# A change to a kernel

A Trainium2 kernel in raw Bass. Each change is traced through the code before it is run; then its result is given, and at the end why.

## The inputs

From the reference program:

~~~python
D_MODEL = 1024
BATCH = 1
SEQ = 512
DEPTH = 2
DEC_BATCH = 8
DEC_SEQ = 1
PAST_LEN = 2048
PAGE_SIZE = 128
MIX_HALF = D_MODEL // 2
SC_WIDTH = MIX_HALF
SC_K = 3
GLA_HEADS = 4
GLA_DV = MIX_HALF // GLA_HEADS
GLA_DK = GLA_DV // 2
GLA_RANK = 16
GLA_TAU = 16.0
GLA_CHUNK = 16
FOX_HEADS = 8
FOX_HD = MIX_HALF // FOX_HEADS
Q_BLOCK = 128
FOX_BIAS_LO = 3.0
FOX_BIAS_HI = 12.0
CF_WIDTH = MIX_HALF
CF_K = 31
D_FF = ((8 * D_MODEL + 3 * 256 - 1) // (3 * 256)) * 256
DN_ALPHA = (2 * DEPTH) ** 0.25
DN_BETA = (8 * DEPTH) ** -0.25
EPS = 1e-5
AB_SPLITS = (SC_WIDTH, SC_WIDTH, SC_WIDTH, GLA_HEADS * GLA_DK, GLA_HEADS * GLA_DK, GLA_HEADS * GLA_DV, GLA_HEADS * GLA_DV, GLA_RANK)
CD_SPLITS = (FOX_HEADS * FOX_HD, FOX_HEADS * FOX_HD, FOX_HEADS * FOX_HD, FOX_HEADS, CF_WIDTH, CF_WIDTH)
F32 = jnp.float32
kernel_name = 'hybrid_conv_gla_fox_conformer_step'
~~~

The reference program's inputs, by name, type and shape:

~~~text
x_prompt: float32 [1, 512, 1024]
x_sample: float32 [8, 1, 1024]
state_conv_a: float32 [8, 2, 512]
state_gla: float32 [8, 4, 64, 128]
cache_k: float32 [160, 128, 8, 64]
cache_v: float32 [160, 128, 8, 64]
cache_logf: float32 [160, 128, 8]
state_conv_d: float32 [8, 30, 512]
page_table: int32 [8, 16]
ab_w_in: float32 [1024, 3088]
ab_conv_w: float32 [3, 512]
gla_w_gate2: float32 [16, 256]
gla_b_gate: float32 [256]
gla_norm_g: float32 [128]
ab_w_out: float32 [1024, 1024]
cd_w_in: float32 [1024, 2568]
fox_b_f: float32 [8]
cf_conv_w: float32 [31, 512]
cf_conv_b: float32 [512]
cf_ln_g: float32 [512]
cf_ln_b: float32 [512]
cd_w_out: float32 [1024, 1024]
ffn_w_in: float32 [2, 1024, 5632]
ffn_w_out: float32 [2, 2816, 1024]
ln_g: float32 [2, 2, 1024]
ln_b: float32 [2, 2, 1024]
~~~

## The kernel

This version passes the check below. Parts that the changes do not touch are left out, as marked.

~~~python
from contextlib import ExitStack
import numpy as np
import concourse.bass as bass
from concourse import mybir
F32 = mybir.dt.float32
F32R = mybir.dt.float32r
BF16 = mybir.dt.bfloat16
I32 = mybir.dt.int32
ALU = mybir.AluOpType
ACT = mybir.ActivationFunctionType
AX = mybir.AxisListType.X
P = 128
D = 1024
KD = D // P
TP = 512
TS = 8
T = TP + TS
HT = T // 2
# ... lines 19 to 39 left out
TILES_CD = 20
AB_V, AB_Q, AB_K, AB_CG, AB_HV, AB_BG, AB_G = 0, 4, 6, 8, 12, 16, 20
CD_Q, CD_K, CD_V, CD_GATE, CD_A = 0, 4, 8, 12, 16
CD_GROUPS = (CD_Q, CD_GATE, CD_A, CD_K, CD_V)
STEPS = 16
TAPS_BESIDE = {(2, 1): 3, (2, 2): 4, (2, 3): 4, (3, 0): 2, (3, 1): 2, (3, 2): 2, (3, 3): 6,
# ... lines 46 to 51 stand in the diff
for _name, _w in _PARAMS:
    PARAM_AT[_name] = _n
    _n += _w
PARAM_COLS = _n
CONST_AT = {"ident": 0, "ones": 128, "later": 256, "scan": 384, "pick": 896, "causal": 904, "rows": 1032, "batch": 1038}
CONST_COLS = 904 + 128 + 6 + 4
IMASK_COLS = LEVELS * 64 + 128
def bass_hybrid_step(nc, A, O):
    with ExitStack() as ctx:
# ... lines 61 to 65 left out
        TB = T * 4
# ... lines 67 to 92 left out
        rstd = keep("rstd", [P, T])
# ... lines 94 to 101 left out
        small_c = keep("small_c", [P, 64])
        small_d = keep("small_d", [P, 64])
        tiny = keep("tiny", [P, 16])
# ... lines 105 to 107 left out
        eps_c = keep("eps_c", [P, 1])
# ... lines 109 to 111 left out
        ident = con[:, 0:128]
        ones = con[:, 128:256]
# ... lines 114 to 122 left out
        gate_t = keep("gate_t", [P, T])
        hid_t = keep("hid_t", [P, T])
        assert base + small[0] <= nc.sbuf_usable_end, (base + small[0], nc.sbuf_usable_end)
        sq = at("sq", [P, KD, T], o_z + 12 * TB)
# ... lines 127 to 153 left out
        pj2 = at("pj2", [P, TILES_CD, T], o_z)
# ... lines 155 to 162 left out
        squares_d = at("squares_d", [P, 4, T], o_z + CD_A * TB)
# ... lines 164 to 187 left out
        ps = ctx.enter_context(nc.psum_tensor("ps", [P, 8, 512], F32))
# ... lines 189 to 198 left out
        acc_free = [sem(f"acc_free{i}") for i in range(2)]
# ... lines 200 to 205 left out
        ln_added = sem("ln_added")
        ln_middle = sem("ln_middle")
        ln_squared = sem("ln_squared")
        ln_sum = sem("ln_sum")
        ln_centered = sem("ln_centered")
        ln_sq = sem("ln_sq")
        ln_var = sem("ln_var")
        ln_veps = sem("ln_veps")
        ln_std = sem("ln_std")
        ln_scaled = sem("ln_scaled")
        ln_out = sem("ln_out")
        ln_sq_added = sem("ln_sq_added")
# ... lines 218 to 246 left out
        s_ready, neg_max, exp_done, p_ready, p_turned, pt_copied, pv_done, o_evac = (
            sem(n) for n in ("s_ready", "neg_max", "exp_done", "p_ready", "p_turned", "pt_copied", "pv_done", "o_evac"))
# ... lines 249 to 257 left out
        m_part, m_rows, r_ready, past_copied, l_copied = (
            sem(n) for n in ("m_part", "m_rows", "r_ready", "past_copied", "l_copied"))
        cv_mean, cv_centered, cv_sq, cv_var, cv_taken, cv_std, cv_scaled, cv_out = (
            sem(n) for n in ("cv_mean", "cv_centered", "cv_sq", "cv_var", "cv_taken", "cv_std", "cv_scaled", "cv_out"))
        block = ctx.enter_context(nc.Block())
        PH = {}
# ... lines 264 to 270 left out
        def halves(ap):
            return ap.rearrange("p (h n) -> p h n", h=2)
        @block.sync
        def _(sp):
# ... lines 275 to 277 left out
            def weight_slot(name, i, j, first=False):
                if not first:
                    sp.wait_ge(w_rest, PH[name][0] + 4 * i + j + 1 - RAW)
# ... lines 281 to 346 left out
            sp.wait_ge(slot_used, SPLIT + PH["cd_in"][0] + TILES_CD)
# ... lines 348 to 363 left out
        def _(act):
            own = [0]
            def link(ins):
                own[0] += 1
                ins.then_inc(act_own, 1)
                act.wait_ge(act_own, own[0])
# ... lines 370 to 413 left out
            def scaled_and_rounded(name, idx, i, j):
# ... lines 415 to 418 left out
                act.wait_ge(acc_free[m % 2], (t + m) // 2 + 2)
# ... lines 420 to 434 left out
            def halves_before_ln(name, idx, inside=None):
                s, _, t, _ = PH[name]
                at = PARAM_AT["ln_gb"] + 16 * LN_OF[idx]
                def of_tile(m):
                    act.wait_ge(acc_free[m % 2], (t + KD + m) // 2 + 2)
# ... lines 440 to 457 left out
            def squares(idx, part):
                for k in range(4 * part, 4 * part + 4):
                    act.wait_ge(ln_centered, LN_BASE[idx] + k + 1)
                    nc.scalar.activation(sq[:, k, :], x[:, k, :], ACT.Square).then_inc(ln_sq, 1)
            def deviation(idx):
                act.wait_ge(ln_var, LN_OF[idx] + 1)
                nc.scalar.activation(halves(rstd[:]), ps[:, 4:6, 0:HT], ACT.Sqrt, bias=eps_c[:, 0:1], scale=1.0 / D)\
                    .then_inc(ln_std, 1)
            def scaled_row(idx, k):
                at = PARAM_AT["ln_gb"] + 16 * LN_OF[idx] + 2 * k
                act.wait_ge(ln_scaled, LN_BASE[idx] + k + 1)
                nc.scalar.activation(x[:, k, :], x[:, k, :], ACT.Identity, bias=par[:, at + 1:at + 2],
                                     scale=par[:, at:at + 1]).then_inc(ln_out, 1)
            def squares_of(idx):
                base = LN_BASE[idx]
                def after_tile(m):
                    for i in CENTERED_AT.get(m, ()):
                        act.wait_ge(ln_centered, base + i + 1)
                        if i >= 2:
                            act.wait_ge(ln_added, i - 1)
                        nc.scalar.activation((gate_t if i == 0 else hid_t)[:], x[:, CENTERED[i], :], ACT.Square).then_inc(ln_sq, 1)
                return after_tile
            def product_and_squares(name, idx):
                after_tile = squares_of(idx)
                product(name, lambda i, j: after_tile(2 * i + j // 2) if j % 2 == 1 else None, peeled=2)
            def normalise_last(idx):
# ... lines 484 to 490 stand in the diff
                m0 = 0 if name == "f0_in" else 22
                def gate(m, first=False):
                    t = gate_0 if first else gate_t
                    at = 2 if first else 0
                    act.wait_ge(gate_scaled, m0 + m + 1)
                    nc.scalar.activation(t[:], t[:], ACT.Silu, bias=wgb[:, at, 1:2]).then_inc(gate_ready, 1)
                def hidden(m, first=False):
                    act.wait_ge(hid_ready, m0 + m + 2)
                    nc.scalar.activation(hh[:, bass.ds(m, 1), :].rearrange("p o n -> p (o n)"), (up_0 if first else hid_t)[:], ACT.Copy)\
# ... lines 500 to 550 left out
            def linear_attention(i):
                if i == 0:
                    act.wait_ge(z_sum, 1)
                    for t in range(2):
                        last = nc.scalar.activation(halves(zpre[:, t, :]), ps[:, 4 + 2 * t:6 + 2 * t, 0:HT], ACT.Identity,
                                                    bias=par[:, PARAM_AT["b_gate"] + t:PARAM_AT["b_gate"] + t + 1])
# ... lines 557 to 559 left out
                    nc.scalar.activation(zexp[:], zexp[:], ACT.Ln, bias=1.0).then_inc(z_log, 1)
                elif i == 1:
# ... lines 562 to 566 left out
                    nc.scalar.activation(tiny[:].rearrange("p (a b) -> p a b", a=2), loga[:, :, TP:T], ACT.Exp).then_inc(sam_decay, 1)
# ... lines 568 to 571 left out
                elif i == 5:
                    for j in range(2):
                        act.wait_ge(acc_free[j], TILES_AB // 2 + 1)
# ... lines 575 to 605 left out
            def outputs_of(two):
# ... lines 607 to 613 left out
                cols = slice(256 * two, 256 * two + 256)
                nc.scalar.activation(rms_sq[:, :, cols], gla_o[:, :, cols], ACT.Square).then_inc(rms_squared, 1)
# ... lines 616 to 619 left out
            def heads_beside(j):
                if j == 0:
                    outputs_of(0)
                elif j == 1:
                    outputs_of(1)
                    act.wait_ge(token_sum, 1)
                    nc.scalar.activation(rms_sq[:, :, TP:T], ps[:, 4, 32:32 + 4 * TS].rearrange("p (h b) -> p h b", h=4),
                                         ACT.Sqrt, bias=eps_c[:, 0:1], scale=1.0 / P).then_inc(rms_std, 1)
# ... lines 628 to 636 left out
            def forget_logits(h):
                act.wait_ge(f_sum, 2 * h + 2)
                nc.scalar.activation(frow[0][:, HT * h:HT * h + HT], ps[:, 4, 0:HT], ACT.Identity,
                                     bias=par_of("b_f", 1)).then_inc(f_read, 1)
# ... lines 641 to 643 left out
            def forget_gates():
# ... lines 645 to 647 left out
                nc.scalar.activation(frow[2][:], frow[1][:], ACT.Ln, bias=1.0).then_inc(f_log, 1)
            def shifted(i, j, done, func=ACT.Identity):
                act.wait_ge(cd_scaled, done + 1)
                dst = pj2[:, CD_GROUPS[i] + j, :]
                nc.scalar.activation(dst, dst, func, bias=wgb[:, 4 * i + j, 1:2]).then_inc(cd_done, 1)
# ... lines 653 to 685 left out
                        forget_gates()
            product("cd_in", tile=at_slot, head=(4, at_slot))
            cached_exps(0)
            def value_tokens(c):
# ... lines 690 to 696 stand in the diff
                for h2 in range(2):
                    last = nc.scalar.activation(prob[:, b, h2, 0:w], ps[:, h2, 0:w], ACT.Exp, bias=tiny[:, 2 * b + h2:2 * b + h2 + 1],
# ... lines 699 to 712 stand in the diff
                nc.scalar.activation(prob_t[:, n % 2, :, 0:w], ps[:, 2:4, 0:w], ACT.Copy).then_inc(pt_copied, 1)
            def conv_squares(h):
                if h == 0:
                    act.wait_ge(conv_sent, 16)
                act.wait_ge(cv_centered, h + 1)
                nc.scalar.activation(squares_d[:, :, HT * h:HT * h + HT], pj2[:, CD_GATE:CD_GATE + 4, HT * h:HT * h + HT], ACT.Square)\
                    .then_inc(cv_sq, 1)
            def conv_deviation():
                act.wait_ge(cv_taken, 2)
                nc.scalar.activation(rstd[:], rstd[:], ACT.Sqrt, bias=eps_c[:, 0:1]).then_inc(cv_std, 1)
            def conv_out():
                g, b = par_of("cf_g", 4), par_of("cf_lb", 4)
                for k in range(4):
                    act.wait_ge(cv_scaled, k + 1)
                    nc.scalar.activation(pj2[:, CD_GATE + k, :], pj2[:, CD_GATE + k, :], ACT.Silu,
                                         bias=b[:, k:k + 1], scale=g[:, k:k + 1]).then_inc(cv_out, 1)
            value_tokens(0)
            value_tokens(1)
# ... lines 731 to 747 stand in the diff
            def conv_norm(j):
                if j == 0:
                    conv_deviation()
                elif j == 1:
                    conv_out()
                elif j == 2:
                    for k in range(4):
                        act.wait_ge(cv_out, k + 1)
                        split_rows(conv_hi, pj2[:, CD_GATE + k, :], k)
            halves_before_ln("cd_out", 3, conv_norm)
            act.wait_ge(out_sent, 16 * OUT_CD)
            gated("f1_in", 3)
            product_and_squares("f1_out", 4)
            normalise_last(4)
        @block.gpsimd
        def _(pool):
# ... lines 764 to 817 left out
            def squares_added(name, idx):
                base = LN_BASE[idx]
                def after_tile(m):
                    for i in CENTERED_AT.get(m, ()):
                        if 1 <= i < KD - 1:
                            pool.wait_ge(ln_sq, base + i + 1)
                            if i > 1:
                                pool.wait_ge(ln_added, i - 1)
                            nc.gpsimd.tensor_tensor(gate_t[:], gate_t[:], hid_t[:], ALU.add).then_inc(ln_added, 1)
                product(name, lambda i, j: after_tile(2 * i + j // 2) if j % 2 == 1 else None, peeled=2)
            nc.gpsimd.memset(eps_c[:], EPS).then_inc(setup, 1)
# ... lines 829 to 879 left out
            nc.gpsimd.tensor_tensor(pj2[:, U:U + 4, TP:T], prod_d[:, :, :, 0], par_of("cf_b", 4)[:, :, None].to_broadcast([P, 4, TS]),
                                    ALU.add).then_inc(d_sampled, 1)
# ... lines 882 to 885 left out
            pool.dma_start(O["kt"], pj2[:, CD_K:CD_K + 4, :]).then_inc(out_sent, 16)
            pool.dma_start(O["vt"], pj2[:, CD_V:CD_V + 4, :]).then_inc(out_sent, 16)
# ... lines 888 to 895 left out
        def _(pe):
# ... lines 897 to 903 left out
            cd_rows = (rows_of(fox_hi) + rows_of(conv_hi), rows_of(fox_lo) + rows_of(conv_lo))
# ... lines 905 to 910 left out
            def product(name, split=None, idx=None, ln=None, rows=x_rows, order=range(KD), behind_tile=None, behind_body=None,
# ... lines 912 to 915 left out
                def body(i, first_slots=False, behind=None):
                    for j in range(4):
# ... lines 918 to 923 left out
                        if name in BLOCKS:
                            par2, tile, first, lastk = j // 2, t // 2 + i, j % 2 == 0, j % 2 == 1
                            if first:
                                pe.wait_ge(acc_free[par2], tile + 1)
# ... lines 928 to 933 left out
                        else:
                            pe.wait_ge(acc_free[j % 2], t // 2 + i * 2 + j // 2 + 1)
                            out = [ps[:, 2 * (j % 2) + h, 0:end - HT if h else HT] for h in range(2)]
                            for nth, k in enumerate(order):
                                if first_weights and k == 4:
                                    pe.wait_ge(w_first_lo, 2)
                                if first_slots and j == 0:
                                    if ln is not None and k == 0:
                                        pe.wait_ge(gb_split, LN_OF[ln] + 1)
# ... lines 943 to 980 left out
            def product_halves(name, split, rows, first, behind=None):
                s, _, t, _ = PH[name]
                hi, lo = rows
                for half in range(2):
                    for j in range(4):
                        pe.wait_ge(w_rest, s + 4 * half + j + 1)
                        for t2 in range(2):
                            m = KD * half + 2 * j + t2
                            pe.wait_ge(acc_free[t2], (t + m) // 2 + 1)
                            out = [ps[:, 2 * t2 + h, 0:HT] for h in range(2)]
                            for k in range(4):
                                if j == 0 and t2 == 0:
                                    pe.wait_ge(x_split, split + 4 * half + k + 1)
                                mm = three(out, j % 2, 4 * (first ^ half) + k, 4 * t2 + k, hi, lo, k == 0, k == 3)
                            mm.then_inc(slot_used if t2 else half_done, 1)
                            if half == 0 and behind:
                                behind(2 * j + t2)
            def mean_sums(idx):
                j = LN_OF[idx]
                pe.wait_ge(ln_part, j + 1)
                for h in range(2):
                    nc.tensor.matmul(ps[:, 6 + h, 0:HT], ones, rstd[:, HT * h:HT * h + HT], start=True, stop=False)
                for h in range(2):
                    mm = nc.tensor.matmul(ps[:, 6 + h, 0:HT], ones, x[:, KD - 1, HT * h:HT * h + HT], start=False, stop=True)
# ... lines 1005 to 1027 stand in the diff
                if l >= 2:
                    pe.wait_ge(lv_kept, l - 1)
                for u in range(GC * 4):
                    h2, hp, c = u % 2, u // 2 % 2, u // 4
# ... lines 1032 to 1048 left out
            def linear_attention(i):
# ... lines 1050 to 1057 left out
                elif i == 1:
                    pe.wait_ge(z_log, 1)
                    for j in range(2):
                        pe.wait_ge(acc_free[j], 2 + 1)
# ... lines 1062 to 1214 left out
            def turn_scores(part):
                pe.wait_ge(ks_copied, part + 1)
                pe.wait_ge(s_ready_all, part)
                for s in range(4):
                    mm = nc.tensor.transpose(ps[:, 6, P * s:P * s + P], score_rows[:, P * s:P * s + P], ident)
# ... lines 1220 to 1226 stand in the diff
                        if b == 1:
                            pe.wait_ge(decay_ready, 1)
                        if b == 5:
# ... lines 1230 to 1237 stand in the diff
                            mm = nc.tensor.matmul(ps[32 * g:32 * g + 32, 5 + 2 * (b // 4), P * s:P * s + P],
                                                  q_wide[:, two, 32 * pair:32 * pair + 32], pages[:, s, g, P * pair:P * pair + P],
                                                  start=first and s == 0 and pair == 0, stop=last and s == 3 and pair == 3)
                    mm.then_inc(pages_free, 1)
                if (i, j) == (1, 1):
                    pe.wait_ge(later_in, 1)
                    pe.wait_ge(ln_centered, LN_BASE[1] + KD)
                    for h in range(2):
# ... lines 1246 to 1248 left out
                        mm = nc.tensor.matmul(out, ones, lf_later[:, 8 * h:8 * h + 8, :].rearrange("p g n -> p (g n)"),
# ... lines 1250 to 1261 left out
            def self_scores():
                pe.wait_ge(self_in, 2)
                nc.tensor.matmul(ps[0:1, 4, 0:64], ones[:, 0:1], small_a[:], start=True, stop=False)
                nc.tensor.matmul(ps[0:1, 4, 0:64], ones[0:8, 0:1], small_b[0:8, :], start=False, stop=True).then_inc(self_sum, 1)
            def maxima_turned(part, bank):
                pe.wait_ge(m_part, part + 1)
                nc.tensor.transpose(ps[0:32, bank, P:2 * P], small_a[:, 32 * part:32 * part + 32], ident).then_inc(m_rows, 1)
            def maxima_cast(part, bank):
                pe.wait_ge(m_diag, part + 1)
                nc.tensor.matmul(ps[:, bank, 256:288], ones[0:32, :], small_b[0:32, 0:32], start=True, stop=True).then_inc(m_cast, 1)
            def cached_sums():
                pe.wait_ge(l_part, 1)
                nc.tensor.matmul(ps[:, 6, 0:64], ones, small_c[:], start=True, stop=True)
                nc.tensor.matmul(ps[:, 6, 64:128], ones[0:1, :], s_all[0:1, :, :, PAGES].rearrange("p b h -> p (b h)"),
                                 start=True, stop=True).then_inc(l_sum, 1)
            product("cd_in", split=3 * KD, ln=1, behind_tile=key_slots)
            def values_turned(c):
                if c == 0:
                    pe.wait_ge(acc_free[1], PH["cd_in"][2] // 2 + 10 + 1)
# ... lines 1281 to 1283 left out
                elif c == 3:
                    pe.wait_ge(v_tok, 2)
                for h in range(4):
# ... lines 1287 to 1293 stand in the diff
                    pe.wait_ge(rows_ready, 1)
                    pe.wait_ge(cd_done, 12)
                else:
                    pe.wait_ge(exp_done, n)
                for h2 in range(2):
                    r0 = 64 * h2
                    nc.tensor.matmul(ps[:, h2, 0:w], pj2[r0:r0 + 64, CD_Q + pair, P * tt:P * tt + P],
                                     pj2[r0:r0 + 64, CD_K + pair, 0:w], start=True, stop=False)
                for h2 in range(2):
                    r0 = 64 * h2 + 32 * (pair % 2)
                    nc.tensor.matmul(ps[:, h2, 0:w], left_rows[r0:r0 + 32, P * tt:P * tt + P],
                                     right_rows[pair // 2][r0:r0 + 32, 0:w], start=False, stop=False)
                for h2 in range(2):
                    mm = nc.tensor.matmul(ps[:, h2, P * tt:w], ident_b[:], causal_b[:], start=False, stop=True)
                mm.then_inc(s_ready, 1)
            def turned(n):
                pe.wait_ge(p_ready, n + 1)
                if n == 0:
                    pe.wait_ge(v_tok, 5)
# ... lines 1313 to 1325 stand in the diff
                        r0 = 64 * h2
                        mm = nc.tensor.matmul(ps[r0:r0 + 64, 4, P * tt:P * tt + P], vtok2[:, c, P * pair + r0:P * pair + r0 + 64],
                                              prob_t[:, n % 2, h2, P * c:P * c + P], start=c == 0, stop=c == tt)
                mm.then_inc(pv_done, 1)
# ... lines 1330 to 1340 left out
            def value_sums(part):
                pe.wait_ge(v_masked, part + 1)
                for pair in range(4):
                    mm = nc.tensor.matmul(ps[:, 5 + 2 * part, 4 * pair:4 * pair + 4], v_rows[:, P * pair:P * pair + P],
                                          batch_of, start=True, stop=True)
                mm.then_inc(pv_all, 1)
            def conv_mean(h):
                if h == 0:
                    pe.wait_ge(d_tap, 4 * CF_TAPS)
# ... lines 1350 to 1367 stand in the diff
            for c in range(4):
                values_turned(c)
            for n in range(STEPS):
                if n < STEPS - 1:
                    scores(n + 1)
                if n == 0:
                    maxima_turned(1, 6)
                elif n == 1:
# ... lines 1376 to 1409 stand in the diff
                                          ident[:, row:row + behind - t], start=True, stop=True)
                mm.then_inc(root_cast, 1)
            product("f1_out", idx=4)
# ... lines 1413 to 1416 left out
        def _(dve):
            own = [0]
            V = nc.vector
            def link(ins):
                own[0] += 1
                ins.then_inc(dve_own, 1)
                dve.wait_ge(dve_own, own[0])
            for free in (acc_free[0], acc_free[1], hid_ready):
# ... lines 1425 to 1427 left out
            def copy_tile(name, dst, m, j):
                dve.wait_ge(slot_used, m + (SPLIT + PH[name][0] + 1))
                V.tensor_copy(dst[:, bass.ds(m, 1), :].rearrange("p o (h n) -> p (o h) n", h=2), acc(j))\
                    .then_inc(acc_free[j % 2], 1)
# ... lines 1432 to 1435 left out
            def residual_and_center(name, idx):
# ... lines 1437 to 1439 left out
                for m in range(tiles):
                    dve.wait_ge(slot_used, SPLIT + s + (m + 1) * slots // tiles)
                    V.scalar_tensor_tensor(out=halves(x[:, m, :]), in0=halves(x[:, m, :]), scalar=ALPHA, in1=acc(m),
                                           op0=ALU.mult, op1=ALU.add).then_inc(acc_free[m % 2], 1)
                    if m > 0:
                        dve.wait_ge(acc_free[m % 2], (t + m) // 2 + 2)
                    if m == 1:
                        dve.wait_ge(acc_free[0], t // 2 + 2)
                        link(V.tensor_tensor(rstd[:], x[:, 0, :], x[:, 1, :], ALU.add))
                    elif m == 2:
                        V.tensor_tensor(rstd[:], rstd[:], x[:, 2, :], ALU.add).then_inc(ln_first, 1)
                    elif m == 4:
                        dve.wait_ge(acc_free[1], (t + 3) // 2 + 2)
                        dve.wait_ge(ln_guess, 1)
                    if m >= 4:
                        first = done
                        while done < (3, 5, 7, 8)[m - 4]:
                            k = CENTERED[done]
                            V.scalar_tensor_tensor(out=halves(x[:, k, :]), in0=ps[:, 4:6, 0:HT], scalar=-1.0 / (P * GUESS),
                                                   in1=halves(x[:, k, :]), op0=ALU.mult, op1=ALU.add).then_inc(ln_centered, 1)
# ... lines 1460 to 1471 left out
            def residual(name, idx):
# ... lines 1473 to 1475 left out
                for m in range(tiles):
                    dve.wait_ge(slot_used, SPLIT + s + (m + 1) * slots // tiles)
                    V.scalar_tensor_tensor(out=halves(x[:, m, :]), in0=halves(x[:, m, :]), scalar=ALPHA, in1=acc(m),
                                           op0=ALU.mult, op1=ALU.add).then_inc(acc_free[m % 2], 1)
                    if 0 < m < KD - 1:
                        dve.wait_ge(acc_free[m % 2], (t + m) // 2 + 2)
# ... lines 1482 to 1484 left out
                    if m == 0:
                        dve.wait_ge(gb_hi, LN_OF[idx] + 1)
# ... lines 1487 to 1498 left out
            def first_half(name, m):
                of_half(name, 0, m)
                V.scalar_tensor_tensor(out=halves(x[:, m, :]), in0=halves(x[:, m, :]), scalar=ALPHA, in1=acc(m),
                                       op0=ALU.mult, op1=ALU.add).then_inc(acc_free[m % 2], 1)
            def second_halves(name, idx):
# ... lines 1504 to 1506 left out
                for m in range(KD):
                    of_half(name, 1, m)
                    dve.wait_ge(acc_free[m % 2], (t + KD + m) // 2 + 1)
                    V.tensor_tensor(halves(x[:, m, :]), halves(x[:, m, :]), acc(m), ALU.add).then_inc(acc_free[m % 2], 1)
                    if 0 < m < KD - 1:
                        dve.wait_ge(acc_free[m % 2], (t + KD + m) // 2 + 2)
                        link(V.tensor_tensor(rstd[:], x[:, 0, :] if m == 1 else rstd[:], x[:, m, :], ALU.add))
                        if m == KD - 2:
                            dve.sem_inc(ln_part, 1)
                    if m == 0:
                        dve.wait_ge(gb_hi, LN_OF[idx] + 1)
# ... lines 1518 to 1522 left out
            def mean_of_rows(idx):
                dve.wait_ge(ln_sum, LN_OF[idx] + 1)
                link(V.tensor_scalar(halves(mean[:]), ps[:, 6:8, 0:HT], 1.0 / D, None, ALU.mult))
            def center(idx, ks):
                for k in ks:
                    V.scalar_tensor_tensor(out=halves(x[:, k, :]), in0=ps[:, 6:8, 0:HT], scalar=-1.0 / D,
                                           in1=halves(x[:, k, :]), op0=ALU.mult, op1=ALU.add).then_inc(ln_centered, 1)
# ... lines 1530 to 1537 stand in the diff
            def scale_row(idx, k):
                V.tensor_tensor(x[:, k, :], x[:, k, :], rstd[:], ALU.mult).then_inc(ln_scaled, 1)
            def mean_taken(dst, j, at, copied, count):
                V.tensor_copy(wgb[:, at, :], ps[:, 2 * j + 1, HT:HT + 2]).then_inc(wgb_ready, 1)
                dve.wait_ge(wgb_ready, copied)
                V.scalar_tensor_tensor(out=halves(dst), in0=halves(mean[:]), scalar=wgb[:, at, 0:1], in1=acc(j),
                                       op0=ALU.mult, op1=ALU.subtract).then_inc(acc_free[j], 1)
                dve.wait_ge(acc_free[j], count)
            def scaled(dst):
# ... lines 1547 to 1572 stand in the diff
                    V.tensor_tensor(xl[:, k, 0:T], src(k), xh[:, k, 0:T].bitcast(F32), ALU.subtract).then_inc(x_split, 1)
            def x_rows(k):
                return x[:, k, :]
            def hidden(name, idx):
                s, _, t, _ = PH[name]
# ... lines 1578 to 1590 left out
                def product_of(m, up, gate, at):
                    dve.wait_ge(gate_ready, m + (m0 + 1))
                    V.scalar_tensor_tensor(out=up[:], in0=up[:], scalar=wgb[:, at, 1:2], in1=gate[:], op0=ALU.add, op1=ALU.mult)\
                        .then_inc(hid_ready, 1)
                def pair(m, row=None):
# ... lines 1596 to 1633 left out
            V.tensor_copy(halves(r_t[:]), ps[0:16, 4:6, 0:HT]).then_inc(r_copied, 1)
# ... lines 1635 to 1645 left out
            dve.wait_ge(acc_free[0], 4 + 1)
            dve.wait_ge(acc_free[1], 4 + 1)
# ... lines 1648 to 1729 left out
            def sample_states():
                dve.wait_ge(sam_decayed, 1)
                dve.wait_ge(vb_used, 2)
                V.tensor_tensor(gla_s0[:], gla_s0[:], gla_kv[:], ALU.add).then_inc(sam_state, 1)
# ... lines 1734 to 1744 left out
            for i in range(2, 6):
                for j in range(4):
# ... lines 1747 to 1749 left out
                    elif (i, j) == (4, 0):
                        dve.wait_ge(acc_free[1], 16 // 2 + 1)
# ... lines 1752 to 1759 left out
                    elif (i, j) == (5, 1):
                        conv_a(3)
                        dve.wait_ge(acc_free[1], 20 // 2 + 1)
# ... lines 1763 to 1813 left out
            def roots_of(two):
                dve.wait_ge(rms_std, two + 2)
                V.reciprocal(small_c[:, 8 * two:8 * two + 8], small_c[:, 8 * two:8 * two + 8]).then_inc(root_ready, 1)
# ... lines 1817 to 1852 left out
            def taken(m):
                dve.wait_ge(slot_used, m + (SPLIT + PH["cd_in"][0] + 1))
# ... lines 1855 to 1858 left out
                V.scalar_tensor_tensor(out=halves(tile_of(m)), in0=halves(mean[:]), scalar=wgb[:, m, 0:1], in1=acc(m),
                                       op0=ALU.mult, op1=ALU.subtract).then_inc(acc_free[m % 2], 1)
            def of_rows(m):
                dst = tile_of(m)
                dve.wait_ge(acc_free[m % 2], m // 2 + (CD0 + 2))
# ... lines 1864 to 1930 left out
            def add_decay(part):
                dve.wait_ge(kt_done, part + 1)
                four = slice(4 * part, 4 * part + 4)
                V.tensor_tensor(s_all[:, four, :, 0:PAGES].rearrange("p b h g -> p (b h) g"),
                                ps[:, 6, :].rearrange("p (g c) -> p c g", c=32),
                                decay[:, four].rearrange("p b h g -> p (b h) g"), ALU.add).then_inc(s_ready_all, 1)
# ... lines 1937 to 1951 left out
            def taps(count, tiles):
                for _ in range(count):
                    t = min(range(tiles), key=lambda t: (tapped[t], t))
                    j = tapped[t]
                    if j == CF_TAPS:
                        return
                    out = pj2[:, CD_GATE + t, 0:TP]
                    if j == 0:
                        ins = V.tensor_scalar(out, upad[:, t, 0:TP], wd[:, t, 0:1], par_of("cf_b", 4)[:, t:t + 1], ALU.mult, ALU.add)
                    else:
                        dve.wait_ge(d_tap, tap_of[t])
                        ins = V.scalar_tensor_tensor(out=out, in0=upad[:, t, j:j + TP], scalar=wd[:, t, j:j + 1], in1=out,
                                                     op0=ALU.mult, op1=ALU.add)
                    ins.then_inc(d_tap, 1)
                    taps_issued[0] += 1
                    tapped[t], tap_of[t] = j + 1, taps_issued[0]
            sa = s_all[:].rearrange("p b h g -> p (b h) g")
            def maxima(part):
                dve.wait_ge(s_ready_all, part + 1)
                V.tensor_reduce(small_a[:, 32 * part:32 * part + 32], sa[:, 32 * part:32 * part + 32], AX, ALU.max).then_inc(m_part, 1)
            def maxima_diagonal(part, bank):
                dve.wait_ge(m_rows, part + 1)
                link(V.tensor_reduce(small_c[0:32, 0:1], ps[0:32, bank, P:2 * P], AX, ALU.max))
                V.tensor_scalar(small_b[0:32, 0:32], ident[0:32, 0:32], small_c[0:32, 0:1], None, ALU.mult).then_inc(m_diag, 1)
# ... lines 1976 to 1988 left out
            for i in range(1, 5):
                for j in range(4):
# ... lines 1991 to 2021 left out
                    taps(TAPS_BESIDE.get((i, j), 0), min(4 * i + j - 7, 4))
                    if (i, j) == (3, 3):
                        dve.wait_ge(cd_done, 12)
                        V.tensor_tensor(small_a[:].rearrange("p (a b c) -> p a b c", a=4, b=NB), qblk[:],
# ... lines 2026 to 2032 stand in the diff
                V.reciprocal(tiny[:, 8 + b:10 + b], tiny[:, 4 + b:6 + b]).then_inc(r_ready, 1)
            def evacuate(pair):
                dve.wait_ge(pv_done, 4 * pair + 4)
                V.tensor_copy(pj2[:, CD_Q + pair, 0:TP], ps[:, 4, :]).then_inc(o_evac, 1)
# ... lines 2037 to 2043 left out
            def keep_past(part):
                dve.wait_ge(pv_all, part + 1)
                V.tensor_copy(past[:, 16 * part:16 * part + 16].rearrange("p (b a) -> p b a", a=4),
                              ps[:, 5 + 2 * part, 0:16].rearrange("p (a b) -> p b a", a=4)).then_inc(past_copied, 1)
            def cached_parts():
                dve.wait_ge(p_all, 2)
                V.tensor_reduce(small_c[:], sa, AX, ALU.add).then_inc(l_part, 1)
# ... lines 2051 to 2053 left out
                V.tensor_copy(self_p[:], ps[:, 6, 64:128]).then_inc(l_copied, 1)
            def cols(h):
                return slice(HT * h, HT * h + HT)
            def conv_center(h):
# ... lines 2058 to 2077 stand in the diff
                    maxima_diagonal(1, 6)
                elif n == 1:
                    shift(1, 6)
                elif n == 4:
                    cached_parts()
                elif n == 6:
                    cached_inverse()
                if n == 9:
                    keep_past(0)
                if n == 8:
# ... lines 2088 to 2102 stand in the diff
                r = slice(64 * h2, 64 * h2 + 64)
                def of(ap):
                    return ap.rearrange("p (b a c) -> p a b c", b=NB, a=4)[:, :, :, h2]
                cached = past[r, :].rearrange("p (b a) -> p a b", a=4)
                acc_o = small_a[r, 0:32].rearrange("p (a b) -> p a b", a=4)
                link(V.tensor_tensor(acc_o, of(self_p[r, :]), pj2[r, CD_V:CD_V + 4, TP:T], ALU.mult))
                link(V.tensor_tensor(acc_o, acc_o, cached, ALU.add))
                last = V.tensor_tensor(pj2[r, CD_Q:CD_Q + 4, TP:T], acc_o, of(small_d[r, :]), ALU.mult)
            last.then_inc(y_cd, 1)
            for k in range(4):
# ... lines 2113 to 2120 stand in the diff
            link(V.reciprocal(rstd[:], rstd[:]))
            first_half("cd_out", 3)
            for k in range(4):
                V.tensor_tensor(pj2[:, CD_GATE + k, :], pj2[:, CD_GATE + k, :], rstd[:], ALU.mult).then_inc(cv_scaled, 1)
            for m in range(4, KD - 1):
                first_half("cd_out", m)
            for k in range(4):
                dve.wait_ge(x_hi, 4 * KD + 5 + k)
                V.tensor_tensor(conv_lo[:, k, :], pj2[:, CD_GATE + k, :], conv_hi[:, k, :].bitcast(F32), ALU.subtract).then_inc(x_split, 1)
            first_half("cd_out", KD - 1)
            second_halves("cd_out", 3)
            hidden("f1_in", 3)
            residual_and_center("f1_out", 4)
            normalise_last(4)
LN_BASE = [0, 8, None, 16, 24]
LN_OF = [0, 1, None, 2, 3]
NEXT = {"ab_in": "ab_out", "ab_out": "f0_in", "f0_in": "f0_out", "f0_out": "cd_in", "cd_in": "cd_out",
        "cd_out": "f1_in", "f1_in": "f1_out", "f1_out": None}
HALF_BASE = {"ab_out": 0, "cd_out": 8}
# ... lines 2140 to 2254 left out
~~~

## The check

Each version is built for the chip and then run in the instruction-level simulator with its race detector on. The run must end, and the outputs must be finite and agree with the reference within bounds. A version can fail by a data race, a semaphore race, a deadlock, NaN or inf, wrong values, a read of memory that it has not written, or a refusal by the build. The simulator fills memory that was never written with NaN and refuses most reads of bytes that still belong to an earlier tile.

## Change 1, to the kernel above

~~~diff
--- before.py
+++ after.py
@@ -46,6 +46,7 @@
                (4, 0): 5, (4, 1): 6, (4, 2): 5, (4, 3): 4}
 STEP_TAPS = (4, 5, 7, 6, 7, 6, 7, 6, 7, 7, 6, 7, 6, 0, 0, 0)
 CONV_AT = 13
+UNIT_TILES = (3, 0, 2, 1)
 _PARAMS = [("ln_gb", 64), ("conv_a", 12), ("conv_d", 124), ("cf_b", 4), ("cf_g", 4), ("cf_lb", 4),
            ("b_gate", 2), ("norm_g", 1), ("b_f", 1), ("w_r", 128), ("w_gate2", 256)]
 PARAM_AT, _n = {}, 0
@@ -484,7 +485,7 @@
                 act.wait_ge(ln_sum, LN_OF[idx] + 1)
                 nc.scalar.activation(halves(rstd[:]), ps[:, 6:8, 0:HT], ACT.Square).then_inc(ln_squared, 1)
                 act.wait_ge(token_sum, 3)
-                nc.scalar.activation(small_c[:, 0:5], ps[:, 0, 0:5], ACT.Sqrt, bias=eps_c[:, 0:1], scale=1.0 / D).then_inc(ln_std, 1)
+                nc.scalar.activation(small_c[:, 0:5], ps[:, 4, 0:5], ACT.Sqrt, bias=eps_c[:, 0:1], scale=1.0 / D).then_inc(ln_std, 1)
                 for k in range(KD):
                     scaled_row(idx, k)
             def gated(name, idx):
@@ -690,7 +691,7 @@
                 act.wait_ge(v_turned, c + 2)
                 nc.scalar.activation(vtok2[:, c, :], ps[:, (2, 3, 4, 2)[c], :], ACT.Copy).then_inc(v_tok, 1)
             def exps(n):
-                w, b = P * (n % 4 + 1), n % 2
+                w, b = P * (UNIT_TILES[n % 4] + 1), n % 2
                 act.wait_ge(neg_max, n + 1)
                 if n >= 2:
                     act.wait_ge(p_turned, n - 1)
@@ -699,14 +700,14 @@
                                                 accum_out=tiny[:, 4 + 2 * b + h2:5 + 2 * b + h2])
                 last.then_inc(exp_done, 1)
             def probabilities(n):
-                w, b = P * (n % 4 + 1), n % 2
+                w, b = P * (UNIT_TILES[n % 4] + 1), n % 2
                 act.wait_ge(r_ready, n + 1)
                 for h2 in range(2):
                     last = nc.scalar.activation(prob[:, b, h2, 0:w], prob[:, b, h2, 0:w], ACT.Copy,
                                                 scale=tiny[:, 8 + 2 * b + h2:9 + 2 * b + h2])
                 last.then_inc(p_ready, 1)
             def turned_copy(n):
-                w = P * (n % 4 + 1)
+                w = P * (UNIT_TILES[n % 4] + 1)
                 act.wait_ge(p_turned, n + 1)
                 if n >= 2:
                     act.wait_ge(pv_done, n - 1)
@@ -731,17 +732,16 @@
             exps(0)
             value_tokens(2)
             value_tokens(3)
+            probabilities(0)
             for n in range(STEPS):
-                probabilities(n)
-                if n > 0:
-                    turned_copy(n - 1)
+                turned_copy(n)
                 if n < STEPS - 1:
                     exps(n + 1)
+                    probabilities(n + 1)
                 if n == 3:
                     cached_exps(1)
                 if n in (CONV_AT + 1, CONV_AT + 2):
                     conv_squares(n - CONV_AT - 1)
-            turned_copy(STEPS - 1)
             act.wait_ge(y_cd, 1)
             for k in range(4):
                 split_rows(fox_hi, pj2[:, k, :], k)
@@ -1005,23 +1005,25 @@
                 mm.then_inc(ln_sum, 1)
             def square_sums(idx):
                 pe.wait_ge(ln_sq_added, LN_OF[idx] + 1)
-                for h in range(2):
-                    mm = nc.tensor.matmul(ps[:, 4 + h, 0:HT], ones, sq[:, 0, HT * h:HT * h + HT], start=True, stop=True)
+                for r in range(2):
+                    for h in range(2):
+                        mm = nc.tensor.matmul(ps[:, 4 + h, 0:HT], ones, sq[:, r, HT * h:HT * h + HT], start=r == 0, stop=r == 1)
                 mm.then_inc(ln_var, 1)
             def sums(idx):
                 j, base = LN_OF[idx], LN_BASE[idx]
                 pe.wait_ge(ln_part, j + 1)
                 nc.tensor.matmul(ps[:, 6, 0:HT], ones, rstd[:, 0:HT], start=True, stop=False)
                 nc.tensor.matmul(ps[:, 7, 0:HT], ones, rstd[:, HT:T], start=True, stop=False)
+                pe.wait_ge(acc_free[0], PH["f1_out"][2] // 2 + 3 + 2)
+                pe.wait_ge(ln_added, 6)
+                nc.tensor.matmul(ps[:, 0, 0:HT], ones, gate_t[:, 0:HT], start=True, stop=False)
+                nc.tensor.matmul(ps[:, 1, 0:HT], ones, gate_t[:, HT:T], start=True, stop=False)
                 pe.wait_ge(ln_centered, base + KD)
                 nc.tensor.matmul(ps[:, 6, 0:HT], ones, x[:, KD - 1, 0:HT], start=False, stop=True)
                 nc.tensor.matmul(ps[:, 7, 0:HT], ones, x[:, KD - 1, HT:T], start=False, stop=True).then_inc(ln_sum, 1)
-                pe.wait_ge(ln_added, 6)
-                nc.tensor.matmul(ps[:, 4, 0:HT], ones, gate_t[:, 0:HT], start=True, stop=False)
-                nc.tensor.matmul(ps[:, 5, 0:HT], ones, gate_t[:, HT:T], start=True, stop=False)
                 pe.wait_ge(ln_sq, base + KD)
-                nc.tensor.matmul(ps[:, 4, 0:HT], ones, hid_t[:, 0:HT], start=False, stop=True)
-                nc.tensor.matmul(ps[:, 5, 0:HT], ones, hid_t[:, HT:T], start=False, stop=True).then_inc(ln_var, 1)
+                nc.tensor.matmul(ps[:, 0, 0:HT], ones, hid_t[:, 0:HT], start=False, stop=True)
+                nc.tensor.matmul(ps[:, 1, 0:HT], ones, hid_t[:, HT:T], start=False, stop=True).then_inc(ln_var, 1)
             def level_scores(l):
                 half = P >> (l + 1)
                 pe.wait_ge(lv_qk, l + 1)
@@ -1220,7 +1222,9 @@
                 mm.then_inc(kt_done, 1)
             def key_slots(i, j):
                 two, b = j // 2, 2 * i + j // 2 - 2
-                if j % 2 == 0:
+                if (i, j) == (1, 0):
+                    return
+                if j % 2 == 0 or b == 0:
                     if b == 0:
                         pe.wait_ge(ln_std, 2)
                     else:
@@ -1230,8 +1234,7 @@
                             turn_scores(0)
                     pe.wait_ge(q_staged, b + 1)
                 first, last = b % 4 == 0, b % 4 == 3
-                for h in range(2):
-                    s = 2 * (j % 2) + h
+                for s in range(4) if b == 0 else (2 * (j % 2), 2 * (j % 2) + 1):
                     pe.wait_ge(page_in[s], 64 * b + 64)
                     for pair in range(4):
                         for g in range(4):
@@ -1287,7 +1290,7 @@
                     mm = nc.tensor.transpose(ps[:, (2, 3, 4, 2)[c], P * h:P * h + P], pj2[:, CD_V + h, P * c:P * c + P], ident)
                 mm.then_inc(v_turned, 1)
             def scores(n):
-                pair, tt = n // 4, n % 4
+                pair, tt = n // 4, UNIT_TILES[n % 4]
                 w = P * (tt + 1)
                 if n == 0:
                     pe.wait_ge(acc_free[0], PH["cd_in"][2] // 2 + 10 + 1)
@@ -1313,13 +1316,13 @@
                 else:
                     pe.wait_ge(pt_copied, n)
                 for h2 in range(2):
-                    for c in range(n % 4 + 1):
+                    for c in range(UNIT_TILES[n % 4] + 1):
                         mm = nc.tensor.transpose(ps[:, 2 + h2, P * c:P * c + P], prob[:, n % 2, h2, P * c:P * c + P], ident)
                 mm.then_inc(p_turned, 1)
             def outputs(n):
-                pair, tt = n // 4, n % 4
+                pair, tt = n // 4, UNIT_TILES[n % 4]
                 pe.wait_ge(pt_copied, n + 1)
-                if tt == 0 and pair > 0:
+                if n % 4 == 0 and pair > 0:
                     pe.wait_ge(o_evac, pair)
                 for c in range(tt + 1):
                     for h2 in range(2):
@@ -1350,18 +1353,15 @@
                     pe.wait_ge(l_copied, 1)
                 else:
                     pe.wait_ge(d_sampled, D_SAMPLE_STEPS + 1)
-                    pe.wait_ge(cv_centered, 1)
+                    pe.wait_ge(past_copied, 1)
                 for k in range(4):
-                    mm = nc.tensor.matmul(ps[:, 6, 0:HT], ones, pj2[:, CD_GATE + k, HT * h:HT * h + HT], start=k == 0, stop=k == 3)
+                    mm = nc.tensor.matmul(ps[:, 6 - h, 0:HT], ones, pj2[:, CD_GATE + k, HT * h:HT * h + HT], start=k == 0, stop=k == 3)
                 mm.then_inc(cv_mean, 1)
             def conv_variance(h):
                 pe.wait_ge(cv_sq, h + 1)
-                if h == 0:
-                    pe.wait_ge(cv_centered, 2)
-                else:
-                    pe.wait_ge(cv_taken, 1)
+                pe.wait_ge(cv_centered, h + 1)
                 for k in range(4):
-                    mm = nc.tensor.matmul(ps[:, 6, 0:HT], ones, squares_d[:, k, HT * h:HT * h + HT], start=k == 0, stop=k == 3)
+                    mm = nc.tensor.matmul(ps[:, 6 - h, 0:HT], ones, squares_d[:, k, HT * h:HT * h + HT], start=k == 0, stop=k == 3)
                 mm.then_inc(cv_var, 1)
             scores(0)
             turn_scores(1)
@@ -1376,34 +1376,28 @@
                     maxima_cast(1, 6)
                 elif n == 5:
                     cached_sums()
+                turned(n)
                 value_slot(2 * n)
-                turned(n)
                 value_slot(2 * n + 1)
-                if n > 0:
-                    outputs(n - 1)
+                outputs(n)
                 if n == 8:
                     value_sums(0)
                 if n in (CONV_AT, CONV_AT + 1):
                     conv_mean(n - CONV_AT)
-                elif n == CONV_AT + 2:
-                    conv_variance(0)
-            outputs(STEPS - 1)
             value_sums(1)
-            def conv_sums(m):
-                if m == 0:
-                    conv_variance(1)
-            product_halves("cd_out", 4 * KD, cd_rows, 0, conv_sums)
+            conv_variance(0)
+            conv_variance(1)
+            product_halves("cd_out", 4 * KD, cd_rows, 0)
             product("f1_in", split=5 * KD, ln=3)
             def deviations_by_token():
                 pe.wait_ge(ln_veps, 1)
-                for j in range(2):
-                    pe.wait_ge(acc_free[j], PH["f1_out"][2] // 2 + 3 + 2)
                 for c in range(5):
                     t = min(P * c, T - P)
-                    mm = nc.tensor.matmul(ps[:, 0, c:c + 1], rstd[:, t:t + P], ident[:, 0:1], start=True, stop=True)
+                    mm = nc.tensor.matmul(ps[:, 4, c:c + 1], rstd[:, t:t + P], ident[:, 0:1], start=True, stop=True)
                 mm.then_inc(token_sum, 1)
             def deviations_cast():
                 pe.wait_ge(root_ready, 3)
+                pe.wait_ge(acc_free[1], PH["f1_out"][2] // 2 + 3 + 2)
                 for c, t, behind in ((0, 0, P), (1, P, 2 * P), (2, 2 * P, HT), (2, HT, 3 * P), (3, 3 * P, TP), (4, TP, T)):
                     row = t - min(P * c, T - P)
                     mm = nc.tensor.matmul(ps[:, 2 + t // HT, t % HT:t % HT + behind - t], small_c[:, 8 + c:9 + c].to_broadcast([P, P]),
@@ -1530,8 +1524,7 @@
             def add_squares(idx):
                 dve.wait_ge(ln_sq, LN_BASE[idx] + KD)
                 link(V.tensor_tensor(sq[:, 0:4, :], sq[:, 0:4, :], sq[:, 4:8, :], ALU.add))
-                link(V.tensor_tensor(sq[:, 0:2, :], sq[:, 0:2, :], sq[:, 2:4, :], ALU.add))
-                V.tensor_tensor(sq[:, 0, :], sq[:, 0, :], sq[:, 1, :], ALU.add).then_inc(ln_sq_added, 1)
+                V.tensor_tensor(sq[:, 0:2, :], sq[:, 0:2, :], sq[:, 2:4, :], ALU.add).then_inc(ln_sq_added, 1)
             def inverse_deviation(idx):
                 dve.wait_ge(ln_std, LN_OF[idx] + 1)
                 link(V.reciprocal(rstd[:], rstd[:]))
@@ -1547,26 +1540,25 @@
                 return V.scalar_tensor_tensor(out=dst, in0=dst, scalar=-1.0, in1=rstd[:], op0=ALU.mult, op1=ALU.mult)
             def normalise_last(idx):
                 base = LN_BASE[idx]
-                dve.wait_ge(ln_squared, 1)
+                dve.wait_ge(ln_sum, LN_OF[idx] + 1)
                 def center(k):
                     return V.scalar_tensor_tensor(out=halves(x[:, k, :]), in0=ps[:, 6:8, 0:HT], scalar=-1.0 / D,
                                                   in1=halves(x[:, k, :]), op0=ALU.mult, op1=ALU.add).then_inc(ln_middle, 1)
                 center(0)
+                dve.wait_ge(ln_squared, 1)
                 dve.wait_ge(ln_var, LN_OF[idx] + 1)
-                V.scalar_tensor_tensor(out=halves(rstd[:]), in0=halves(rstd[:]), scalar=-1.0 / D, in1=ps[:, 4:6, 0:HT],
+                V.scalar_tensor_tensor(out=halves(rstd[:]), in0=halves(rstd[:]), scalar=-1.0 / D, in1=ps[:, 0:2, 0:HT],
                                        op0=ALU.mult, op1=ALU.add).then_inc(ln_veps, 1)
-                for k in range(1, 4):
+                for k in range(1, 5):
                     center(k)
                 dve.wait_ge(ln_std, LN_OF[idx] + 1)
                 V.reciprocal(small_c[:, 8:13], small_c[:, 0:5]).then_inc(root_ready, 1)
-                center(4)
-                center(5)
+                for k in range(5, KD):
+                    center(k)
                 dve.wait_ge(root_cast, 3)
                 for k in range(KD):
                     dve.wait_ge(ln_middle, k + 1)
                     V.tensor_tensor(halves(x[:, k, :]), halves(x[:, k, :]), ps[:, 2:4, 0:HT], ALU.mult).then_inc(ln_scaled, 1)
-                    if k + 6 < KD:
-                        center(k + 6)
             def rest_rows(src, lo):
                 for k in range(KD):
                     dve.wait_ge(x_hi, lo + k + 1)
@@ -2026,7 +2018,7 @@
                                         pj2[:, CD_K:CD_K + 4, TP:T][:, :, :, None].to_broadcast([P, 4, NB, 2]), ALU.mult).then_inc(self_in, 1)
             def unit_max(n):
                 dve.wait_ge(s_ready, n + 1)
-                V.tensor_reduce(tiny[:, n % 2 * 2:n % 2 * 2 + 2], ps[:, 0:2, 0:P * (n % 4 + 1)], AX, ALU.max, negate=True).then_inc(neg_max, 1)
+                V.tensor_reduce(tiny[:, n % 2 * 2:n % 2 * 2 + 2], ps[:, 0:2, 0:P * (UNIT_TILES[n % 4] + 1)], AX, ALU.max, negate=True).then_inc(neg_max, 1)
             def inverse_sum(n):
                 b = n % 2 * 2
                 dve.wait_ge(exp_done, n + 1)
@@ -2058,20 +2050,19 @@
                 dve.wait_ge(cv_mean, h + 1)
                 for k in range(4):
                     row = pj2[:, CD_GATE + k, cols(h)]
-                    last = V.scalar_tensor_tensor(out=row, in0=ps[:, 6, 0:HT], scalar=-1.0 / 512, in1=row, op0=ALU.mult, op1=ALU.add)
+                    last = V.scalar_tensor_tensor(out=row, in0=ps[:, 6 - h, 0:HT], scalar=-1.0 / 512, in1=row, op0=ALU.mult, op1=ALU.add)
                 last.then_inc(cv_centered, 1)
             def conv_variance(h):
                 dve.wait_ge(cv_var, h + 1)
-                V.tensor_scalar(rstd[:, cols(h)], ps[:, 6, 0:HT], 1.0 / 512, None, ALU.mult).then_inc(cv_taken, 1)
+                V.tensor_scalar(rstd[:, cols(h)], ps[:, 6 - h, 0:HT], 1.0 / 512, None, ALU.mult).then_inc(cv_taken, 1)
             unit_max(0)
             dve.wait_ge(p_all, 1)
             for b in range(2):
                 stage_p(b)
             add_decay(1)
             maxima(1)
+            inverse_sum(0)
             for n in range(STEPS):
-                inverse_sum(n)
-                taps(min(2, STEP_TAPS[n]), 4)
                 if n < STEPS - 1:
                     unit_max(n + 1)
                 if n == 0:
@@ -2088,15 +2079,18 @@
                     mask_values(0)
                 if n >= 2 and n % 2 == 0 and n // 2 + 1 < NB:
                     stage_p(n // 2 + 1)
-                if n >= 4 and n % 4 == 1:
+                if n >= 4 and n % 4 == 0:
                     evacuate(n // 4 - 1)
-                taps(max(0, STEP_TAPS[n] - 2), 4)
+                taps(min(3, STEP_TAPS[n]), 4)
+                if n < STEPS - 1:
+                    inverse_sum(n + 1)
+                taps(max(0, STEP_TAPS[n] - 3), 4)
                 if n in (CONV_AT + 1, CONV_AT + 2):
                     conv_center(n - CONV_AT - 1)
             assert tapped == [CF_TAPS] * 4
             mask_values(1)
+            evacuate(3)
             keep_past(1)
-            evacuate(3)
             dve.wait_ge(past_copied, 2)
             dve.wait_ge(l_copied, 1)
             for h2 in range(2):
@@ -2113,8 +2107,8 @@
                 dve.wait_ge(x_hi, 4 * KD + 1 + k)
                 V.tensor_tensor(fox_lo[:, k, :], pj2[:, CD_Q + k, :], fox_hi[:, k, :].bitcast(F32), ALU.subtract).then_inc(x_split, 1)
             conv_variance(0)
+            conv_variance(1)
             first_half("cd_out", 0)
-            conv_variance(1)
             first_half("cd_out", 1)
             first_half("cd_out", 2)
             dve.wait_ge(cv_std, 1)
~~~

### Trace

1. Hunks in order.
- `UNIT_TILES = (3, 0, 2, 1)` is added.
- ACT `normalise_last`: the Sqrt reads bank 4 instead of bank 0.
- `exps`, `probabilities`, `turned_copy`: widths come from UNIT_TILES (prob, prob_t, tiny).
- ACT loop: `probabilities(0)` is hoisted; each trip is turned_copy(n), exps(n+1), probabilities(n+1).
- PE `square_sums`: two rows of sq into banks 4 and 5. PE `sums`: squares move to banks 0 and 1, with a new acc_free[0] wait.
- `key_slots`: (1,0) returns and (1,1) does four slots.
- `scores`, `turned`, `outputs`: tile order; o_evac test on `n % 4 == 0`.
- Conv sums: banks 6 and 5, with new waits. PE loop: outputs(n) in its own trip, both conv variances before `product_halves`.
- `deviations_by_token`: bank 4; the acc_free waits move.
- DVE: `add_squares` loses one add; `normalise_last`, unit_max, the conv banks, the loop order and the conv_variance position change.

2. Attention loop, first trips: can it lock?
- DVE: unit_max(0), stage_p, add_decay(1), maxima(1), inverse_sum(0) on exp_done 1. ACT: exps(0), tokens, probabilities(0) on r_ready 1, turned_copy(0) on p_turned 1.
- PE: scores(0), turn_scores(1), values_turned 0 to 3, then scores(1) on exp_done 1, maxima_turned, turned(0) on p_ready 1 and v_tok 5, outputs(0) on pt_copied 1.
- ACT exps(1) needs neg_max 2, from unit_max(1) on s_ready 2, already issued by PE. Each wait points back to something issued without it.

3. Middle trip, n=4.
- PE scores(5) needs exp_done 5, from exps(4) in ACT trip 3. DVE unit_max(5) follows, then cached_parts on p_all 2 (ACT end of trip 3), stage_p(3), then `evacuate(0)` on pv_done 4, met by outputs(3) in PE trip 3.
- outputs(4) waits o_evac 1. DVE reaches that without needing outputs(4). inverse_sum(5) waits exp_done 6, from exps(5), whose neg_max 6 came earlier in the same DVE trip. The p_turned 4 it also needs was met in trip 3.
- Last trip, n=15: turned(15), slots 30 and 31, outputs(15), value_sums(1). DVE runs mask_values(1), evacuate(3) on pv_done 16, keep_past(1) on pv_all 2. No cycle is found; the waits inside stage_p, shift and mask_values are left out.

4. Are the double buffers still safe with the widths 512, 128, 384, 256?
- Banks 0 and 1: scores(n+1) waits exp_done n+1, and exps(n) waited for unit_max(n).
- prob: exps(n+1) waits p_turned n, which is turned(n-1). prob_t: turned_copy(n) waits pv_done n-1, which is outputs(n-2). Banks 2 and 3: turned(n) waits pt_copied n.
- tiny columns 8 to 11: inverse_sum(n+1) waits exp_done n+2; exps(n+1) itself waited p_turned n, so probabilities(n-1) has been read out.
- The in-place step prob to prob goes through exp_done and r_ready, so the ACT read after write has a semaphore between.

5. Does n=0 with tt=3 read anything too early?
- scores(0) reads all K columns and Q columns 384 to 511 after `cd_done, 12` and `rows_ready, 1`; neither wait was repeated for later units before.
- outputs(0) reads vtok2 c=0..3. turned(0) waited v_tok 5, which counts past all four copies, and it precedes outputs(0) on PE. Banks 2, 3 and 4 are also released by that count.
- The allocation of prob is left out, so whether its columns 128 to 511 alias something older at exps(0) cannot be read here.

6. Bank 4 accumulation. Each output group is c=0 start to c=tt stop, and the two h2 groups sit on different quadrants. A later start clears bits over the bank, not data (the Trainium skill, PSUM), and finished columns do not accumulate again. Tiles 3, 0, 2, 1 fill all 512 columns before evacuate.

7. Conv sums.
- Mean 0 uses bank 6 after l_copied. Mean 1 uses bank 5 after past_copied 1, from keep_past(0) in DVE trip 9, the last reader of that bank; slots for b of 4 and up use bank 7.
- Variance h reuses bank 6-h after cv_centered h+1, so center h has read it. Center 1 reads bank 5 and variance 0 writes bank 6: separate banks.
- Taps: min(3,x)+max(0,x-3)=x, so totals and the assert are unchanged. cv_taken reaches 2 before conv_deviation, and DVE now issues both variances before first_half 0.

8. key_slots. At (1,1) b=0 and the guard `or b == 0` takes the ln_std 2 and q_staged 1 waits. It runs s=0..3, each with page_in[s] 64 and one pages_free increment. By the end of (1,1) the total is four, as before; start is s=0 pair 0, unchanged.

9. square_sums. `link` completes the 4-row add, and rows 0 and 1 are finished by one add with ln_sq_added. PE adds row 0 with start, row 1 without; banks 4 and 5 hold one open group each. The sum is the same.

10. The last norm, PE side.
- Banks 0 and 1 hold tile m=6 of f1_out. acc_free[0] starts at one and counts m=0,2,4,6, so t//2+5 is exactly `// 2 + 3 + 2`. gate_t is final at ln_added 6, hid_t at ln_sq base+8. ln_added depends on squares and not on ln_sum, so there is no cycle.
- Bank 4 takes the token sums after ln_veps; its readers were the guessed-mean centerings, all before ln_centered base+8. Banks 2 and 3 are released by the moved acc_free[1] wait in `deviations_cast`.

11. center(0) now waits only ln_sum. Does it overwrite x[:, 0] while ACT squares it?
- ln_sum comes after `ln_added, 6`, which needs ln_sq base+7, so squares i=0..6 are complete. By `(3, 5, 7, 8)[m - 4]`, seven rows are centred after m=6, which must be rows 0 to 6; the eighth is row 7. Row 0 is free.

12. Is center(0) ordered with the ACT Square of banks 6 and 7?
- ACT waits ln_sum and reads `ps[:, 6:8, 0:HT]`; DVE waits ln_sum and reads the same two banks. Nothing orders these two reads; the old ln_squared wait did.
- Neither writes PSUM, so no value differs by order. The Trainium skill's PSUM page counts read against read as a collision on the chip, with wrong data. Whether the race detector reports two reads is not shown. rstd itself is safe: DVE touches it only after ln_squared.

13. Rest of DVE `normalise_last`. ln_var 4 precedes the combination, whose one PSUM input is banks 0 to 1. Centers 0, then 1 to 4, then 5 to 7 make eight; each scale waits ln_middle k+1. root_cast 3 follows root_ready 3. Counts agree.

14. Weighing. Values, counts and waits agree throughout. The riskiest new access is center(0) beside ACT's Square. Its write is closed by `pe.wait_ge(ln_added, 6)`, but its PSUM read stays unordered with another read. A detector that treats read against read as a bank conflict would give a B; one that looks for a write in the pair gives a pass. The forecast is a pass, with that conflict as the main doubt.

Verdict before the run: it passes the check (chance of passing: 64 in 100).

### Result

The version failed with a data race.

~~~text
PsumBankConflict: PSUM bank conflict (core 0): Activation READ(ps) and the earlier DVE READ(ps) both use PSUM bank 6, partitions 0-31, and nothing orders them: the earlier instruction is DVE instruction #981 and engine Activation is only synchronized with DVE instructions through #980.
Prior Instruction I-11291 : DVE TensorScalarPtr wait:S[ln_sum]>=4 out=[dt.float32@x_49_set:[[4160, 128], [1, 520]]] in=[dt.float32@ps_set+3072:[[4096, 128], [512, 2], [1, 260]], -0.0009765625, dt.float32@x_49_set:[[4160, 128], [1, 520]]] op0=AluOpType.mult reverse0=False op1=AluOpType.add reverse1=False apply_transpose=False is_tensor_scalar_addr=False is_scalar_tensor_tensor=True is_tensor_tensor_scan=False negate_second_output=False  update:S[ln_middle]++1
Current Instruction I-2764 : ACT Activation wait:S[ln_sum]>=4 out=[dt.float32@rstd_62_set:[[520, 128], [1, 520]]] in=[dt.float32@ps_set+3072:[[4096, 128], [512, 2], [1, 260]], 0, 1, 0] func=ActivationFunctionType.Square  update:S[ln_squared]++1
~~~

## Trying a fix

Step 12 already found it. The DVE instruction #981 that waits `S[ln_sum]>=4` and updates `ln_middle` is `center(0)`; the Activation that updates `ln_squared` is the Square. Both read banks 6 and 7, unordered. The `ln_squared` wait belongs before `center(0)` again; it already implies `ln_sum`.

~~~diff
--- before.py
+++ after.py
@@ -1541,10 +1541,9 @@
             def normalise_last(idx):
                 base = LN_BASE[idx]
-                dve.wait_ge(ln_sum, LN_OF[idx] + 1)
+                dve.wait_ge(ln_squared, 1)
                 def center(k):
                     return V.scalar_tensor_tensor(out=halves(x[:, k, :]), in0=ps[:, 6:8, 0:HT], scalar=-1.0 / D,
                                                   in1=halves(x[:, k, :]), op0=ALU.mult, op1=ALU.add).then_inc(ln_middle, 1)
                 center(0)
-                dve.wait_ge(ln_squared, 1)
                 dve.wait_ge(ln_var, LN_OF[idx] + 1)
                 V.scalar_tensor_tensor(out=halves(rstd[:]), in0=halves(rstd[:]), scalar=-1.0 / D, in1=ps[:, 0:2, 0:HT],
~~~

The Square waits only for `ln_sum`, so the DVE wait cannot close a cycle, and every center then follows the Square's read of banks 6 and 7. No count changes. The other new PSUM uses, banks 0, 1 and 4 here and 5 and 6 in the conv sums, have waits between engines. A second fault hidden behind this one, likely in left-out lines, is the remaining doubt. Chance of passing: 86 in 100.

The patched version passed the check.

The run confirms that the message's pair was the fault and that no second one hid behind it in this check; the patched version was not run on a chip. The patch cures the fault with a real order. It gives up the one overlap of `center(0)` with the Square, while the rest of change 1 stays. The printed lines show no other place with this slip.

## Why change 1 failed

The rule comes from the message and from the Trainium skill's page on PSUM: ScalarE and VectorE may not access one bank and quadrant at once, reads against reads included. Before the change, `dve.wait_ge(ln_squared, 1)` ahead of `center(0)` made DVE wait for the Square's completion.

A chip would be harmed when the reads overlap: the page reports `PSUM_COLLISION`, status 1004, and mostly wrong data for colliding reads. The same count of `ln_sum` satisfies both waits, so the two reads can overlap (not run).

The trace in hindsight. Step 12 found the pair, then said that "no value differs by order" because neither access writes PSUM, and in the same step cited the page by which colliding reads return wrong data. The first statement holds only for reads that do not overlap, and nothing kept these two apart. Step 14's sentence that values, counts and waits "agree throughout" is false for the waits, and its forecast of a pass was wrong; it left open that the detector might look for a write in the pair. The page's rule goes by bank and quadrant, whatever the direction of access. The two waits on `ln_sum` and the two `ps[:, 6:8, 0:HT]` operands were enough to show a hazard on the chip; that the check reports two reads is shown by the message.

Step 7 says that slots for b of 4 and up use bank 7. The printed `5 + 2 * (b // 4)` stands in `key_slots`; for the values only the result banks, `5 + 2 * part`, are printed, so that claim is an inference. The counts in steps 10 and 11 (`t // 2 + 5`, six increments of `ln_added`) hold.

To carry over. When a wait on another engine's completion is moved below a PSUM read, check whether that engine can access the same bank and quadrant at that time: two reads by ScalarE and VectorE need an order just as a write and a read do.
